# A change to a kernel

A Trainium2 kernel in Tile for eight cores. Each change is traced through the code before it is run; then its result is given, and at the end why.

## The inputs

From the reference program:

~~~python
D_MODEL = 1024
BATCH = 1
SEQ = 1024
DEPTH = 1
CHUNK = 64
EPS = 1e-6
D_MIX = D_MODEL
CONV_K = 4
SSD_HEADS = 8
SSD_HEAD_DIM = 64
SSD_DIM = SSD_HEADS * SSD_HEAD_DIM
SSD_GROUPS = 2
SSD_STATE = 128
SSD_CONV_DIM = SSD_DIM + 2 * SSD_GROUPS * SSD_STATE
ATT_HEADS = 4
ATT_KV_HEADS = 2
ATT_HEAD_DIM = 64
ATT_DIM = ATT_HEADS * ATT_HEAD_DIM
ATT_KV_DIM = ATT_KV_HEADS * ATT_HEAD_DIM
WINDOW = 128
WIN_CHUNKS = WINDOW // CHUNK
GDN_HEADS = 4
GDN_HEAD_K = 64
GDN_HEAD_V = 64
GDN_KDIM = GDN_HEADS * GDN_HEAD_K
GDN_DIM = GDN_HEADS * GDN_HEAD_V
GDN_CONV_DIM = 2 * GDN_KDIM + GDN_DIM
FF = ((8 * D_MODEL // 3 + 255) // 256) * 256
IN_SIZES = (ATT_DIM, ATT_KV_DIM, ATT_KV_DIM,
            SSD_DIM, SSD_CONV_DIM, SSD_HEADS,
            GDN_CONV_DIM, GDN_DIM, GDN_HEADS, GDN_HEADS)
IN_COLS = sum(IN_SIZES)
kernel_name = "hybrid_ssd_swa_gdn_sandwich_block"
_drawn_inputs = setup_float32
def setup_float32(seed: int = 0) -> dict:
    key = jax.random.key(0)
    ks = jax.random.split(key, 24)
    L = DEPTH
    def nrm(k, shape, scale):
        return jax.random.normal(k, shape, jnp.float32) * scale
    def gain(k, shape):
        return 1.0 + 0.05 * jax.random.normal(k, shape, jnp.float32)
    def dt_bias_init(k, shape):
        u = jax.random.uniform(k, shape, jnp.float32, math.log(1e-3), math.log(1e-1))
        dtv = jnp.exp(u)
        return dtv + jnp.log(-jnp.expm1(-dtv))
    def a_log_init(k, shape):
        return jnp.log(jax.random.uniform(k, shape, jnp.float32, 1.0, 16.0))
    return {
        "x": nrm(ks[0], (BATCH, SEQ, D_MODEL), 1.0),
        "pre_mix_norm": gain(ks[1], (L, D_MODEL)),
        "post_mix_norm": gain(ks[2], (L, D_MODEL)),
        "pre_ffn_norm": gain(ks[3], (L, D_MODEL)),
        "post_ffn_norm": gain(ks[4], (L, D_MODEL)),
        "w_in": nrm(ks[5], (L, D_MODEL, IN_COLS), D_MODEL ** -0.5),
        "w_out": nrm(ks[6], (L, D_MIX, D_MODEL), D_MIX ** -0.5),
        "attn_sinks": nrm(ks[7], (L, ATT_HEADS), 0.5),
        "ssd_conv_w": nrm(ks[8], (L, CONV_K, SSD_CONV_DIM), CONV_K ** -0.5),
        "ssd_conv_b": nrm(ks[9], (L, SSD_CONV_DIM), 0.01),
        "ssd_dt_bias": dt_bias_init(ks[10], (L, SSD_HEADS)),
        "ssd_A_log": a_log_init(ks[11], (L, SSD_HEADS)),
        "ssd_D": 1.0 + 0.1 * jax.random.normal(ks[12], (L, SSD_HEADS), jnp.float32),
        "ssd_norm_w": gain(ks[13], (L, SSD_DIM)),
        "gdn_conv_w": nrm(ks[14], (L, CONV_K, GDN_CONV_DIM), CONV_K ** -0.5),
        "gdn_dt_bias": dt_bias_init(ks[15], (L, GDN_HEADS)),
        "gdn_A_log": a_log_init(ks[16], (L, GDN_HEADS)),
        "gdn_norm_w": gain(ks[17], (L, GDN_HEAD_V)),
        "ffn_w_gate": nrm(ks[18], (L, D_MODEL, FF), D_MODEL ** -0.5),
        "ffn_w_up": nrm(ks[19], (L, D_MODEL, FF), D_MODEL ** -0.5),
        "ffn_w_down": nrm(ks[20], (L, FF, D_MODEL), FF ** -0.5),
    }
def setup_float32(seed=0):
    import zlib
    import numpy as np
    out = dict(_drawn_inputs(seed))
    spreads = {}
    factors = {'attn_sinks': 64.0,
     'ssd_conv_b': 5.464,
     'gdn_dt_bias': 34.68,
     'gdn_norm_w': 3.663,
     'gdn_A_log': 8.0}
    for name, (base, spread) in spreads.items():
        noise = np.random.default_rng([zlib.crc32(name.encode()), seed]).standard_normal(out[name].shape)
        drawn = base * np.exp(spread * noise) if base else spread * noise
        out[name] = __import__('jax').numpy.asarray(drawn.astype(out[name].dtype))
    for name, factor in factors.items():
        out[name] = (out[name] * factor).astype(out[name].dtype)
    return out
def setup_inputs():
    return {k: jnp.asarray(v).astype(jnp.bfloat16) for k, v in setup_float32(0).items()}
~~~

## The kernel

This version passes the check below. Parts that the changes do not touch are left out, as marked.

~~~python
import numpy as np
import ml_dtypes
import concourse.bass as bass
import concourse.tile as tile
from concourse import mybir
from concourse.replica_groups import PhysicalAddress, get_dma_mask_from_physical, logical_to_physical_core_id
BF = mybir.dt.bfloat16
F32 = mybir.dt.float32
ACT = mybir.ActivationFunctionType
ALU = mybir.AluOpType
AX = mybir.AxisListType
EPS = 1e-6
NEG = -30000.0
GROUPS = [list(range(8))]
NK = 8
FF = 2816
NF = FF // 128
def input_shard_spec():
    return {}
def _tables():
    i = np.arange(128)
    cols = []
# ... lines 23 to 51 left out
NCST = 6 * 128 + 7 * 64
def kernel(tc: tile.TileContext, ins: dict, outs: list) -> None:
# ... lines 54 to 60 left out
    V, S, G, PE = nc.vector, nc.scalar, nc.gpsimd, nc.tensor
    from contextlib import ExitStack
    with ExitStack() as es:
        P = es.enter_context(tc.sbuf_pool(name="pers", bufs=1))
        PSP = es.enter_context(tc.psum_pool(name="ps", bufs=1))
        cnt = [0]
        PSB = {"ps": 4, "gz": 4}
        def ps(shape, dt=F32, tag="ps"):
            cnt[0] += 1
            return PSP.tile(shape, dt, tag=tag, name=f"ps{cnt[0]}", bufs=PSB[tag])
        def T(shape, dt=BF, name=None, tag=None, bufs=1):
            cnt[0] += 1
            return P.tile(shape, dt, name=f"{name or 't'}_{cnt[0]}", tag=tag or name or f"t{cnt[0]}", bufs=bufs)
        def slot(name):
            return T([128, 8192], name=name, tag="ring", bufs=5)
        es.enter_context(tc.manual_schedule(engines={mybir.EngineType.PE, mybir.EngineType.Activation, mybir.EngineType.DVE, mybir.EngineType.SP}))
# ... lines 77 to 79 left out
        g1z = wg1[:, 6144:8192].rearrange("p (k c) -> p k c", k=8)
# ... lines 81 to 112 left out
        nc.sync.dma_start(out=cst[:, 768:NCST], in_=const_d[:, 768:NCST])
        ws1 = slot("ws1")
        s1 = ws1[:, 0:8192].rearrange("p (k c) -> p k c", k=8)
        nc.sync.dma_start(out=s1[:, :, 512:768], in_=win[:, :, 1536:1792])
        nc.sync.dma_start(out=g1[:, :, 0:256], in_=win[:, :, 2056:2312])
        nc.sync.dma_start(out=s1[:, :, 0:512], in_=win[:, :, 1024:1536])
        nc.sync.dma_start(out=s1[:, :, 768:1024], in_=win[:, :, 1792:2048])
        nc.sync.dma_start(out=g1z, in_=win[:, :, 2824:3080])
        V.memset(prb[:], 0.0)
        nc.sync.dma_start(out=scl[:, 28:36], in_=ins["ssd_D"][0, :].partition_broadcast(128))
        nc.sync.dma_start(out=scl[:, 24:28], in_=ins["attn_sinks"][0, :].partition_broadcast(128))
        wa1 = slot("wa1")
        a1 = wa1[:, 0:8192].rearrange("p (k c) -> p k c", k=8)
        for j in range(2):
            for g in range(2):
                nc.sync.dma_start(out=a1[:, :, j * 128 + g * 64:j * 128 + g * 64 + 64], in_=win[:, :, (2 * g + j) * 64:(2 * g + j) * 64 + 64])
        nc.sync.dma_start(out=a1[:, :, 256:512], in_=win[:, :, 256:512])
        nc.sync.dma_start(out=a1[:, :, 512:1024], in_=win[:, :, 512:1024])
        attb = T([128, 1024], name="attb")
        nc.sync.dma_start(out=attb[:], in_=bias_d[bass.ds(sp_pid, 1), :, :].rearrange("a p f -> (a p) f"))
        nc.sync.dma_start(out=prb[32:40, :], in_=ins["pre_ffn_norm"][0, :].rearrange("(a b) -> a b", b=128))
        nc.sync.dma_start(out=prb[40:44, :], in_=ins["ssd_norm_w"][0, :].rearrange("(a b) -> a b", b=128))
        nc.sync.dma_start(out=prb[44:45, 0:64], in_=ins["gdn_norm_w"][:, :])
        nc.sync.dma_start(out=prb[44:45, 64:128], in_=ins["gdn_norm_w"][:, :])
        pmb = T([128, 1024], name="pmb")
        nc.sync.dma_start(out=pmb[:], in_=ins["post_mix_norm"][0, :].partition_broadcast(128))
        wo_ = slot("wout")
        wout = wo_[:, 0:8192].rearrange("p (k c) -> p k c", k=8)
        wod = ins["w_out"][0].rearrange("(k p) c -> p k c", p=128)
        for k in range(0, 8, 4):
            nc.sync.dma_start(out=wout[:, k:k + 4, :], in_=wod[:, k:k + 4, :])
        wgd = ins["ffn_w_gate"][0].rearrange("(k p) c -> p k c", p=128)
        wud = ins["ffn_w_up"][0].rearrange("(k p) c -> p k c", p=128)
        wdd = ins["ffn_w_down"][0].rearrange("(k p) c -> p k c", p=128)
        gu, wd = [], []
        def load_gu(i):
            n = min(512, FF - i * 512)
            t = slot(f"gu{i}")
            tg = t[:, 0:8 * n].rearrange("p (k c) -> p k c", k=8)
            tu = t[:, 8 * n:16 * n].rearrange("p (k c) -> p k c", k=8)
            for k in range(0, 8, 4):
                nc.sync.dma_start(out=tg[:, k:k + 4, :], in_=wgd[:, k:k + 4, i * 512:i * 512 + n])
                nc.sync.dma_start(out=tu[:, k:k + 4, :], in_=wud[:, k:k + 4, i * 512:i * 512 + n])
            gu.append((tg, tu, n))
        def load_wd(i):
            n = min(8, NF - i * 8)
            t = slot(f"wd{i}")
            td = t[:, 0:n * 1024].rearrange("p (k c) -> p k c", k=n)
            for k in range(0, n, 2):
                nc.sync.dma_start(out=td[:, k:k + 2, :], in_=wdd[:, i * 8 + k:i * 8 + k + 2, :])
            wd.append(td)
        ident = cst[:, 0:128]
        identh = cst[:, 128:256]
        mgt = cst[:, 256:384]
        mle = cst[:, 384:512]
        ones = cst[:, 512:640]
        negm = cst[:, 640:768]
        def lvl(k):
            return cst[:, 768 + k * 64: 832 + k * 64]
# ... lines 172 to 180 left out
        v_pid = nc.vector.partition_id()
        nc.gpsimd.dma_start(out=cbr[0:1, :], in_=ins["ssd_conv_b"][:, :])
        def rsqrt(dst, src, scale, tmp):
            S.activation(tmp, src, ACT.Ln, scale=scale, bias=epsb[:, 0:1])
            return S.activation(dst, tmp, ACT.Exp, scale=-0.5)
        def warm(pw, n):
            for _ in range(n):
                PE.matmul(pw[:], lhsT=wz[:, 0:128], rhs=wz[:], start=True, stop=True)
        ssq = T([128, 2], F32, name="ssq")
        rst = T([128, 2], F32, name="rst")
        lnv = T([128, 2], F32, name="lnv")
        hTo = T([128, NK, 256], name="hTo")
# ... lines 193 to 197 left out
        pw = ps([128, 512], tag="gz")
        warm(pw, 4)
        pst0 = ps([128, 128], BF, tag="gz")
# ... lines 201 to 205 left out
        def diag_v(n):
            for _ in range(n):
                i, b = kd.pop(0)
                V.tensor_scalar(dgg[:, i, b, :], identh, pwg[:, i, b:b + 1], None, op0=ALU.mult)
        def diag_p(d, w_, b):
            G.tensor_tensor(d[:, :, b, :], idb, w_[:, :, b:b + 1].to_broadcast([128, 4, 128]), op=ALU.mult)
# ... lines 212 to 223 left out
        def xT(i, hf):
            pt = ps([128, 4, 128])
            xx = (xp, xo)[i]
            for k in range(4):
                kk = hf * 4 + k
                PE.matmul(pt[:, k, :], lhsT=xx[:, kk * 128:(kk + 1) * 128], rhs=dr[i][:], start=True, stop=True)
            return pt
        def pmw(hf, n):
            return prmT[:, 24 + hf * 4:28 + hf * 4].unsqueeze(2).to_broadcast([128, 4, n])
# ... lines 233 to 253 left out
        pg = {}
        def gproj(lo, js=(0, 1), tag="gz"):
            if 0 in js:
                pg[lo] = ps([128, 2, 131], tag=tag)
            for j in js:
                c = gcol[lo + j]
                for k in range(NK):
                    PE.matmul(pg[lo][:, j, :], lhsT=g1[:, k, c:c + 128], rhs=hTo[:, k, 125:256], start=(k == 0), stop=(k == NK - 1))
# ... lines 262 to 289 left out
        def decay_rr(lo):
            r2 = T([128, 2, 4, 128], name="rr", bufs=2)
            for z, eng in ((1, G), (0, V if lo == 8 else G)):
                eng.tensor_tensor(r2[:, z], mle.unsqueeze(1).to_broadcast([128, 4, 128]),
                                  dah[:, z, lo:lo + 4].unsqueeze(2).to_broadcast([128, 4, 128]), op=ALU.mult)
            rrt[lo] = r2
        def decay_pe(lo):
            pe = ps([128, 4, 128])
            for z in range(2):
                PE.matmul(pe[:], lhsT=mgt, rhs=rrt[lo][:, z], start=(z == 0), stop=(z == 1))
            return pe
        decay_rr(8)
        gq = T([128, 4, 128], name="gq")
        gv = T([128, 2, 128], name="gv")
        pc, th = {}, {}
        def gconv_e(lo):
            S.copy(gT[:, lo:lo + 2, :], pg[lo][:])
        def gconv_a(lo):
            pc[lo] = ps([128, 2, 128])
            for t in (lo, lo + 1):
                blk = gcol[t] // 128
                for i in range(4):
                    PE.matmul(pc[lo][:, t - lo, :], lhsT=dgg[:, i, blk, :], rhs=gT[:, t, i:i + 128], start=(i == 0), stop=(i == 3))
        def gconv_t(lo):
            th[lo] = T([128, 2, 128], F32, name="th", bufs=3)
            S.activation(th[lo][:], pc[lo][:], ACT.Tanh)
        def gconv_m(lo, dst):
            V.scalar_tensor_tensor(dst, th[lo][:], 1.0, pc[lo][:], op0=ALU.add, op1=ALU.mult)
        beta = T([128, 4], F32, name="beta")
# ... lines 319 to 322 left out
        TP = [T([128, 640], name=f"TP{hf}") for hf in range(2)]
# ... lines 324 to 333 left out
        srun = T([128, 8, 64], F32, name="srun")
# ... lines 335 to 342 left out
        pn = ps([128, 4], tag="gz")
        for t in range(2):
            PE.matmul(pn[:, t * 2:t * 2 + 2], lhsT=sq[:, t, :], rhs=hsel[:], start=True, stop=True)
        pcs = ps([128, 3, 12], tag="gz")
# ... lines 347 to 349 left out
        pst1 = ps([128, 128], BF, tag="gz")
        PE.transpose(pst1[:], prs[:], ident)
        gproj(4)
        AN = T([128, 4, 128], name="AN")
# ... lines 354 to 374 left out
        for b in (4, 5, 0, 1, 2, 3, 6, 7):
            diag_p(dgs, pws, b)
        def bc4(a):
            return a.unsqueeze(2).to_broadcast([128, 4, 64])
        def bc8(a):
            return a.unsqueeze(2).to_broadcast([128, 8, 64])
        sT = T([128, 8, 131], name="sT")
        sxb = T([128, 8, 128], name="sxb")
        sx, sB, sC = sxb[:, 0:4], sxb[:, 4:6], sxb[:, 6:8]
        Es = T([128, 8, 128], name="Es")
# ... lines 385 to 391 left out
        qet = T([128, 4, 64], name="qet")
# ... lines 393 to 396 left out
        pp, sc, pE = {}, {}, {}
        def ps_a(lo, j):
            if j == 0:
                pp[lo] = ps([128, 2, 131])
            t = lo + j
            for k in range(NK):
                PE.matmul(pp[lo][:, j, :], lhsT=s1[:, k, t * 128:t * 128 + 128], rhs=hTo[:, k, 125:256], start=(k == 0), stop=(k == NK - 1))
        def ps_e(lo, eng):
            (S.copy if eng is S else V.tensor_copy)(sT[:, lo:lo + 2, :], pp[lo][:])
        def ps_c(lo):
            sc[lo] = ps([128, 2, 128])
            for j in range(2):
                t = lo + j
                PE.matmul(sc[lo][:, j, :], lhsT=cbr[:, t * 128:t * 128 + 128], rhs=hrow[:], start=True, stop=False)
                for i in range(4):
                    PE.matmul(sc[lo][:, j, :], lhsT=dgs[:, i, t, :], rhs=sT[:, t, i:i + 128], start=False, stop=(i == 3))
        def ps_t(lo):
            th[lo] = T([128, 2, 128], F32, name="th", bufs=3)
            S.activation(th[lo][:], sc[lo][:], ACT.Tanh)
        def ps_m(lo):
            V.scalar_tensor_tensor(sxb[:, lo:lo + 2, :], th[lo][:], 1.0, sc[lo][:], op0=ALU.add, op1=ALU.mult)
        hold = {}
        def st_kv_T():
            hold["pkq"] = ps([128, 4, 128], BF)
            for t in range(2):
                PE.transpose(hold["pkq"][:, t, :], gq[:, t, :], ident)
                PE.transpose(hold["pkq"][:, 2 + t, :], gv[:, t, :], ident)
        def st_kv_e():
            S.copy(kqv[:, 0:8], hold["pkq"][:].rearrange("p t (h d) -> p (t h) d", h=2))
        def st_kv_s():
            V.tensor_scalar(ngeg[:], ex[:, 0, 8:12], -1.0, None, op0=ALU.mult)
            V.tensor_tensor(nk[:], ns[:, 0:4], rn[:, 0:4], op=ALU.mult)
            V.tensor_tensor(br[:], beta[:], rn[:, 0:4], op=ALU.mult)
            V.tensor_tensor(kdsc[:], rn[:, 0:4], ex[:, 1, 8:12], op=ALU.mult)
        def st_kv_g():
            G.tensor_tensor(rwv[:, :, 0:64], kqv[:, 0:4, :], bc4(ngeg[:]), op=ALU.mult)
            G.tensor_tensor(rwv[:, :, 64:128], kqv[:, 4:8, :], bc4(nk[:]), op=ALU.mult)
            G.tensor_tensor(kdt[:], kqv[:, 0:4, :], bc4(kdsc[:]), op=ALU.mult)
            for par in range(2):
                sl = slice(par * 64, par * 64 + 64)
                G.tensor_tensor(gI[sl], cst[sl, par * 64:par * 64 + 64].unsqueeze(1).to_broadcast([64, 2, 64]),
                                ex[sl, 2, 8:12].rearrange("p (t a) -> p t a", a=2)[:, :, par:par + 1].to_broadcast([64, 2, 64]), op=ALU.mult)
        def st_q_T():
            hold["pq"] = ps([128, 2, 128], BF)
            for t in range(2):
                PE.transpose(hold["pq"][:, t, :], gq[:, 2 + t, :], ident)
        def st_q_e():
            S.copy(kqv[:, 8:12], hold["pq"][:].rearrange("p t (h d) -> p (t h) d", h=2))
        def st_E(lo):
            pE[lo] = decay_pe(lo)
        def st_Ee(lo):
            S.activation(Es[:, lo:lo + 4, :], pE[lo][:], ACT.Exp)
        def st_T(lo):
            if lo == 4:
                hold["ptb"] = ps([128, 2, 128], BF)
                for t in range(2):
                    PE.transpose(hold["ptb"][:, t, :], sB[:, t, :], ident)
            else:
                hold[lo] = ps([128, 2, 128], BF)
                for t in range(2):
                    PE.transpose(hold[lo][:, t, :], sx[:, lo + t, :], ident)
        def st_Te(lo):
            if lo == 4:
                S.copy(Bt[:], hold["ptb"][:])
            else:
                S.copy(xt_[:, lo * 2:lo * 2 + 4, :], hold[lo][:].rearrange("p t (h d) -> p (t h) d", h=2))
        def st_x(lo):
            h = slice(lo * 2, lo * 2 + 4)
            G.tensor_tensor(xdt[:, h, :], xt_[:, h, :], bc4(sp[:, h]), op=ALU.mult)
            G.tensor_tensor(xdec[:, h, :], xdt[:, h, :], bc4(ex[:, 1, h]), op=ALU.mult)
        def st_state():
            hold["pst"] = ps([128, 2, 256])
            for g in range(2):
                PE.matmul(hold["pst"][:, g, :], lhsT=Bt[:, g, :], rhs=xdec[:, g * 4:g * 4 + 4, :], start=True, stop=True)
        def st_state_e():
            S.copy(ssend[:, :, 0:64], hold["pst"][:].rearrange("p g (h d) -> p (g h) d", h=4))
# ... lines 473 to 477 left out
        def st_ssend():
            with tc.collective(replica_groups=GROUPS, shared_outs=[srecv32[:]], sems=1, stream="s") as cc:
                (recv,) = cc.sems
                inc = cc.remote_dma_broadcast_einops(srecv32[:], ssend32[:], remote_sem=recv, rearrange="R P S F -> S P R F")
                cc.wait_inc(recv, inc, acquire=[srecv32[:]])
        def ss_pref(c):
            if c == 0:
                V.tensor_copy(srun[:, 1, :], srecv[:, 0, 0:64])
            else:
                V.scalar_tensor_tensor(srun[:, c + 1, :], srun[:, c, :], srecv32[:, c, 32:33], srecv[:, c, 0:64], op0=ALU.mult, op1=ALU.add)
        def ss_ent():
            S.copy(ent[:], srun[:])
            with tc.collective(replica_groups=GROUPS, shared_outs=[Pv8[:]], sems=1, stream="s2") as cc:
                (recv,) = cc.sems
                inc = cc.remote_dma_broadcast_einops(Pv8[:], ent[:], remote_sem=recv, rearrange="R P S F -> S P R F")
                cc.wait_inc(recv, inc, acquire=[Pv8[:]])
        szs = T([128, 512], name="szs")
        szg = T([128, 256], name="szg")
        mix = T([128, 1024], name="mix")
        mixT = T([128, NK, 128], name="mixT")
        def z_p(nm, w_, lo, n, ks):
            if ks[0] == 0:
                hold[nm] = ps([128, 512])
            for k in ks:
                PE.matmul(hold[nm][:, 0:n], lhsT=hTo[:, k, 128:256], rhs=w_[:, k, lo:lo + n], start=(k == 0), stop=(k == NK - 1))
        def z_t(nm, n):
            hold[nm + "t"] = T([128, 512], F32, name="f2k", bufs=3)
            S.activation(hold[nm + "t"][:, 0:n], hold[nm][:, 0:n], ACT.Tanh, scale=0.5)
        def z_m(nm, dst, n):
            V.scalar_tensor_tensor(dst[:], hold[nm + "t"][:, 0:n], 1.0, hold[nm][:, 0:n], op0=ALU.add, op1=ALU.mult)
        G.memset(srun[:, 0, :], 0.0)
# ... lines 509 to 525 left out
        ]
        def fill(n=1):
            for _ in range(n):
                if stages:
                    for f in stages.pop(0):
                        f()
        def nb_(ap, b, half):
            return ap.rearrange("p (n t b) -> p n t b", t=2, b=b)[:, :, half, :]
        def cp(ap, b):
            return ap.rearrange("p (n b) -> p n b", b=b)
        for k in range(7):
# ... lines 537 to 539 left out
                pz = ps([128, 3, 128], tag="gz")
# ... lines 541 to 548 left out
            for hf in range(2):
                Z = Zall[:, k, hf * 256:hf * 256 + 256]
# ... lines 551 to 554 left out
            for hf in range(2):
                pz = bank[hf]
                Z = Zall[:, k, hf * 256:hf * 256 + 256]
# ... lines 558 to 564 left out
            for hf in range(2):
# ... lines 566 to 568 left out
                V.tensor_tensor(nb_(Pm[hf], b, 1), cp(pz[:, 1, :], b), nb_(Pm[hf], b, 1), op=ALU.add)
            fill()
        WU = T([128, 2, 4, 64], name="WU")
        gsend32 = T([128, 128], F32, name="gsend")
        gsend = gsend32[:].bitcast(BF)
        gsM = gsend[:, 0:128].rearrange("p (t d) -> p t d", t=2)
        gsN = gsend[:, 128:256].rearrange("p (t d) -> p t d", t=2)
        pmn = ps([128, 2, 2, 64], tag="gz")
        for t in range(2):
            pwu = ps([128, 2, 128], tag="gz")
            for c in range(2):
                PE.matmul(pwu[:, c, :], lhsT=Pm[t][:, c * 128:c * 128 + 128], rhs=rwv[:, 2 * t + c, :], start=True, stop=True)
            V.tensor_tensor(WU[:, :, 2 * t:2 * t + 2, :], pwu[:].rearrange("p c (a d) -> p a c d", a=2),
                            br[:, 2 * t:2 * t + 2].unsqueeze(1).unsqueeze(3).to_broadcast([128, 2, 2, 64]), op=ALU.mult)
        fill(1)
        for t in range(2):
            for par in range(2):
                hh, o_ = 2 * t + par, par * 64
                PE.matmul(pmn[o_:o_ + 64, t, 0, :], lhsT=WU[:, 0, hh, :], rhs=kdt[:, hh, :], start=True, stop=True)
                PE.matmul(pmn[o_:o_ + 64, t, 1, :], lhsT=kdt[:, hh, :], rhs=WU[:, 1, hh, :], start=True, stop=True)
        V.tensor_tensor(gsM, pmn[:, :, 0, :], gI[:], op=ALU.add)
        V.tensor_copy(gsN, pmn[:, :, 1, :])
        grecv32 = T([128, 8, 128], F32, name="grecv")
        grecv = grecv32[:].rearrange("p c f -> p (c f)").bitcast(BF).rearrange("p (c f) -> p c f", c=8)
        with tc.collective(replica_groups=GROUPS, shared_outs=[grecv32[:]], sems=1, stream="g") as cc:
            (recv,) = cc.sems
            inc = cc.remote_dma_broadcast_einops(grecv32[:], gsend32[:], remote_sem=recv, repeat="R p f -> S p R f")
            cc.wait_inc(recv, inc, acquire=[grecv32[:]])
        pq = ps([128, 2, 128])
        for j in range(2):
            for k in range(NK):
                PE.matmul(pq[:, j, :], lhsT=a1[:, k, j * 128:j * 128 + 128], rhs=hTo[:, k, 128:256], start=(k == 0), stop=(k == NK - 1))
        fill(99)
        st_state()
        st_state_e()
        st_ssend()
        ps_e(6, S)
        gate = T([1, 24], F32, name="gate")
        nc.sync.dma_start(out=gate[:, 0:8], in_=gsend32[0:1, 120:128])
        nc.sync.dma_start(out=gate[:, 8:16], in_=ssend32[0:1, 7, 16:24])
        load_gu(0)
        qsb = T([128, 2, 128], name="qsb")
        S.mul(qsb[:], pq[:], 0.125)
        pk = ps([128, 256])
        for k in range(NK):
            PE.matmul(pk[:], lhsT=a1[:, k, 256:384], rhs=hTo[:, k, :], start=(k == 0), stop=(k == NK - 1))
        ksb = T([128, 256], name="ksb")
        S.copy(ksb[:], pk[:])
        V.tensor_tensor(sq[:, 2:4], gq[:, 2:4], gq[:, 2:4], op=ALU.mult)
        G.tensor_tensor(Eg[:], Eg[:], mle.unsqueeze(1).to_broadcast([128, 4, 128]), op=ALU.mult)
        ps_c(6)
        ps_t(6)
        st_q_T()
        pn2 = ps([128, 4], tag="gz")
        for t in range(2):
            PE.matmul(pn2[:, t * 2:t * 2 + 2], lhsT=sq[:, 2 + t, :], rhs=hsel[:], start=True, stop=True)
        V.tensor_scalar(ns[:, 4:8], pn2[:], EPS, None, op0=ALU.add)
        ps_m(6)
        st_q_e()
        G.tensor_tensor(qet[:], kqv[:, 8:12, :], bc4(ex[:, 0, 8:12]), op=ALU.mult)
        G.tensor_tensor(rn[:, 4:8], ns[:, 4:8], mhalf[:], op=ALU.pow)
        pv = ps([128, 2, 128])
        for t in range(2):
            for k in range(NK):
                PE.matmul(pv[:, t, :], lhsT=hTo[:, k, t * 128:(t + 1) * 128], rhs=a1[:, k, 384:512], start=(k == 0), stop=(k == NK - 1))
        vsb = T([128, 2, 128], name="vsb")
        S.copy(vsb[:], pv[:])
        st_E(4)
        st_Ee(4)
        pbc = ps([128, 2, 128], tag="gz")
        for g in range(2):
            PE.matmul(pbc[:, g, :], lhsT=sB[:, g, :], rhs=sC[:, g, :], start=True, stop=True)
        scr = T([128, 7168], name="dg")
        def sb(lo, n, dt=BF):
            a = scr[:, lo:lo + n]
            return a.bitcast(F32) if dt == F32 else a
        MT = sb(0, 1024).rearrange("p (h c) -> p h c", h=8)
        ysz = sb(1024, 1024, F32)
        eas = sb(2048, 1024, F32)
        pbm = sb(3072, 256).rearrange("p (g c) -> p g c", g=2)
        pbs = sb(3328, 256).rearrange("p (g c) -> p g c", g=2)
        g_ = sb(6144, 512)
        scz = T([128, 3584], name="Zall")
        def sz(lo, n, dt=BF):
            a = scz[:, lo:lo + n]
            return a.bitcast(F32) if dt == F32 else a
        QK = sz(0, 512).rearrange("p (h c) -> p h c", h=4)
        qw = sz(512, 512).rearrange("p (h c) -> p h c", h=4)
        S.copy(pbs, pbc[:])
        G.tensor_tensor(pbm, pbs, mle.unsqueeze(1).to_broadcast([128, 2, 128]), op=ALU.mult)
        for g in range(2):
            G.tensor_tensor(MT[:, g * 4:g * 4 + 4, :], pbm[:, g, :].unsqueeze(1).to_broadcast([128, 4, 128]), Es[:, g * 4:g * 4 + 4, :], op=ALU.mult)
        pqw = ps([128, 4, 128], BF, tag="gz")
        for t in range(2):
            PE.transpose(pqw[:, 2 + t, :], WU[:, 0, 2 * t:2 * t + 2, :].rearrange("p h d -> p (h d)"), ident)
        for t in range(2):
            PE.transpose(pqw[:, t, :], qet[:, 2 * t:2 * t + 2, :].rearrange("p h d -> p (h d)"), ident)
        pss = []
        def at_s(g):
            p_ = ps([128, 2, 256])
            PE.matmul(p_[:].rearrange("p j k -> p (j k)"), lhsT=ident, rhs=attb[:, g * 512:g * 512 + 512], start=True, stop=False)
            for j in range(2):
                PE.matmul(p_[:, j, :], lhsT=qsb[g * 64:g * 64 + 64, j, :], rhs=ksb[g * 64:g * 64 + 64, :], start=False, stop=(j == 1))
            pss.append(p_)
        pqk = []
        def st_qk(par):
            pqk.append(ps([128, 2, 128], tag="gz"))
            for t in range(2):
                PE.matmul(pqk[par][:, t, :], lhsT=gq[par * 64:par * 64 + 64, t, :], rhs=gq[par * 64:par * 64 + 64, 2 + t, :], start=True, stop=True)
        def st_qkm(par):
            for t in range(2):
                hh = 2 * t + par
                V.scalar_tensor_tensor(QK[:, hh, :], pqk[par][:, t, :], rn[:, hh:hh + 1], Eg[:, hh, :], op0=ALU.mult, op1=ALU.mult)
        mx = T([128, 4], F32, name="mx")
        nmx = T([128, 4], F32, name="nmx")
        es_ = T([128, 4], F32, name="es_")
        den = T([128, 4], F32, name="den")
        psb = T([128, 4, 256], name="xp")
        def at_mx(g):
            V.tensor_reduce(mx[:, 2 * g:2 * g + 2], pss[g][:], axis=AX.X, op=ALU.max)
        def at_nm():
            V.tensor_tensor(mx[:], mx[:], scl[:, 24:28], op=ALU.max)
            V.tensor_scalar(nmx[:], mx[:], -1.0, None, op0=ALU.mult)
            V.tensor_tensor(es_[:], scl[:, 24:28], mx[:], op=ALU.subtract)
        def at_exp(h):
            S.activation(psb[:, h, :], pss[h // 2][:, h % 2, :], ACT.Exp, bias=nmx[:, h:h + 1], accum_out=den[:, h:h + 1])
        pTT = T([128, 8, 128], name="junk")
        def at_T():
            hold["ptp"] = ps([128, 8, 128], BF)
            for h in range(4):
                for t in range(2):
                    PE.transpose(hold["ptp"][:, h * 2 + t, :], psb[:, h, t * 128:(t + 1) * 128], ident)
        def at_Te(e, sl):
            (S.copy if e is S else V.tensor_copy)(pTT[:, sl], hold["ptp"][:, sl])
        def at_o():
            hold["po"] = ps([128, 4, 64])
            for h in range(4):
                g = h // 2
                for t in range(2):
                    PE.matmul(hold["po"][:, h, :], lhsT=pTT[:, h * 2 + t, :], rhs=vsb[:, t, g * 64:g * 64 + 64], start=(t == 0), stop=(t == 1))
        def at_m():
            V.tensor_tensor(den[:], den[:], es_[:], op=ALU.add)
            V.reciprocal(den[:], den[:])
            V.tensor_tensor(mix[:, 0:256].rearrange("p (h d) -> p h d", h=4), hold["po"][:],
                            den[:].unsqueeze(2).to_broadcast([128, 4, 64]), op=ALU.mult)
        def at_mT():
            hold["pmt0"] = ps([128, 2, 128], BF)
            for k in range(2):
                PE.transpose(hold["pmt0"][:, k, :], mix[:, k * 128:(k + 1) * 128], ident)
        def at_mTe():
            S.copy(mixT[:, 0:2, :], hold["pmt0"][:])
        xD = sz(1024, 512).rearrange("p (h d) -> p h d", h=8)
        G.tensor_tensor(xD, xt_[:], bc8(scl[:, 28:36]), op=ALU.mult)
        prbT = T([128, 48], F32, name="prbT")
        def ss_yd():
            hold["pyd"] = ps([128, 8, 64])
            for hh in range(8):
                PE.matmul(hold["pyd"][:, hh, :], lhsT=MT[:, hh, :], rhs=xdt[:, hh, :], start=True, stop=False)
                PE.matmul(hold["pyd"][:, hh, :], lhsT=ident, rhs=xD[:, hh, :], start=False, stop=True)
        def ss_ys():
            V.tensor_tensor(ysz, hold["pyd"][:].rearrange("p a b -> p (a b)"), szs[:], op=ALU.mult)
        def ss_ga():
            G.tensor_tensor(eas.rearrange("p (h d) -> p h d", h=8), szs[:].rearrange("p (h d) -> p h d", h=8), bc8(ex[:, 0, 0:8]), op=ALU.mult)
        def ss_yo():
            hold["pyo"] = ps([128, 2, 256])
            for g in range(2):
                PE.matmul(hold["pyo"][:, g, :], lhsT=sC[:, g, :], rhs=Pv[:, g * 256:g * 256 + 256], start=True, stop=True)
# ... lines 736 to 741 left out
        def ss_g(g):
            sl = slice(g * 256, g * 256 + 256)
            V.tensor_tensor(yo[:, sl], hold["pyo"][:, g, :], eas[:, sl], op=ALU.mult)
            V.tensor_tensor(g_[:, sl], yo[:, sl], ysz[:, sl], op=ALU.add)
        def ss_q(g):
            sl = slice(g * 256, g * 256 + 256)
            S.activation(jk[:, sl], g_[:, sl], ACT.Square, accum_out=gssS[:, g:g + 1])
        def ss_r():
            rsqrt(grsS[:], gssS[:], 0.25 / 256, lnS[:])
        def ss_d():
            for g in range(2):
                V.tensor_scalar(drs[g][:], identh, grsS[:, g:g + 1], None, op0=ALU.mult)
        def ss_mT():
            hold["pmt1"] = ps([128, 4, 128])
            for k in range(4):
                PE.matmul(hold["pmt1"][:, k, :], lhsT=g_[:, k * 128:k * 128 + 128], rhs=drs[k // 2][:], start=True, stop=True)
        def ss_mTe():
            V.tensor_tensor(mixT[:, 2:4, :], hold["pmt1"][:, 0:2, :], prbT[:, 40:42].unsqueeze(2).to_broadcast([128, 2, 128]), op=ALU.mult)
            for k in (2, 3):
                S.activation(mixT[:, 2 + k, :], hold["pmt1"][:, k, :], ACT.Copy, scale=prbT[:, 40 + k:41 + k])
        RM = grecv[:, :, 0:128].rearrange("p c (t d) -> p c t d", t=2)
        RN = grecv[:, :, 128:256].rearrange("p c (t d) -> p c t d", t=2)
        Sall = sz(1536, 1024).rearrange("p (c d) -> p c d", c=8)
        V.memset(Sall[:, 0, :], 0.0)
        rq8 = T([128, 4], F32, name="rq8")
        rq64 = T([128, 4], F32, name="rq64")
        for c in range(7):
            ss_pref(c)
        ss_ent()
        V.tensor_copy(Sall[:, 1, :].rearrange("p (t d) -> p t d", t=2), RN[:, 0])
        def scan(c):
            pS = ps([128, 2, 64], tag="gz")
            for hh in range(4):
                o_, t = (hh % 2) * 64, hh // 2
                PE.matmul(pS[o_:o_ + 64, t, :], lhsT=RM[o_:o_ + 64, c, t, :], rhs=Sall[o_:o_ + 64, c, t * 64:t * 64 + 64], start=True, stop=True)
            V.tensor_tensor(Sall[:, c + 1, :].rearrange("p (t d) -> p t d", t=2), pS[:], RN[:, c], op=ALU.add)
        scan(1)
        at_s(0)
        scan(2)
        at_s(1)
        at_mx(0)
        scan(3)
        z_p("zs", a1, 512, 512, range(0, 3))
        at_mx(1)
        scan(4)
        at_nm()
        V.tensor_copy(qw, pqw[:])
        z_p("zs", a1, 512, 512, range(3, 6))
        at_exp(0)
        at_exp(1)
        scan(5)
        st_qk(0)
        st_qkm(0)
        z_p("zs", a1, 512, 512, range(6, 8))
        at_exp(2)
        at_exp(3)
        scan(6)
        st_qk(1)
        Sb = T([128, 2, 64], name="Sb")
        V.tensor_copy(Sb[:], Sall[:, bass.ds(v_pid, 1), :].rearrange("p a (t d) -> p (a t) d", t=2))
        st_qkm(1)
        V.tensor_scalar(rq8[:], rn[:, 4:8], 0.0625, None, op0=ALU.mult)
        V.scalar_tensor_tensor(rq64[:], rq8[:], 4.0 / 64, rq8[:], op0=ALU.mult, op1=ALU.mult)
        z_p("zg", g1z, 0, 256, range(0, 8))
        z_t("zs", 512)
        z_t("zg", 256)
        S.activation(es_[:], es_[:], ACT.Exp)
        nc.sync.dma_start(out=gate[:, 16:24], in_=srun[0:1, 7, 0:8])
        S.preload_act_table_set("natural_log_exp_and_others")
        for i in range(1, 4):
            load_gu(i)
        vn = T([128, 4, 64], name="vn")
        gss = T([128, 4], F32, name="gss")
        grs = T([128, 4], F32, name="grs")
        lng = T([128, 4], F32, name="lng")
        o2 = sz(2560, 512, F32).rearrange("p (t a e) -> p t a e", t=2, a=2)
        og = sz(3072, 512, F32).rearrange("p (t a e) -> p t a e", t=2, a=2)
        pvn = [ps([128, 2, 64], tag="gz") for _ in range(2)]
        for t in range(2):
            for par in range(2):
                o_ = par * 64
                PE.matmul(pvn[par][:, t, :], lhsT=qw[o_:o_ + 64, 2 + t, :], rhs=Sb[o_:o_ + 64, t, :], start=True, stop=True)
        for par in range(2):
            V.tensor_tensor(vn[:].rearrange("p (t a) d -> p t a d", a=2)[:, :, par, :], pvn[par][:],
                            WU[:, 1].rearrange("p (t a) d -> p t a d", a=2)[:, :, par, :], op=ALU.add)
        z_m("zg", szg, 256)
        at_T()
        at_Te(S, slice(0, 4))
        pog = [ps([128, 2, 64], tag="gz") for _ in range(2)]
        for par in range(2):
            o_ = par * 64
            for t in range(2):
                PE.matmul(pog[par][:, t, :], lhsT=qw[o_:o_ + 64, t, :], rhs=Sb[o_:o_ + 64, t, :], start=True, stop=False)
                PE.matmul(pog[par][:, t, :], lhsT=QK[:, 2 * t + par, :], rhs=vn[:, 2 * t + par, :], start=False, stop=True)
        z_m("zs", szs, 512)
        ss_ga()
        at_Te(S, slice(4, 8))
        szg4 = szg[:].rearrange("p (t a e) -> p t a e", t=2, a=2)
        for par in range(2):
            S.activation(o2[:, :, par, :], pog[par][:], ACT.Square)
            V.tensor_tensor(og[:, :, par, :], pog[par][:], szg4[:, :, par, :], op=ALU.mult)
        at_o()
        ss_yd()
        V.tensor_reduce(gss[:], o2.rearrange("p t a e -> p (t a) e"), axis=AX.X, op=ALU.add)
        V.tensor_tensor(gss[:], gss[:], rq64[:], op=ALU.mult)
        rsqrt(grs[:], gss[:], 1.0, lng[:])
        at_m()
        pstb = ps([128, 128], BF, tag="gz")
        PE.transpose(pstb[:], prb[:], ident)
        at_mT()
        at_mTe()
        ss_yo()
        V.tensor_tensor(grs[:], grs[:], rq8[:], op=ALU.mult)
        V.tensor_tensor(mix[:, 768:1024].rearrange("p (h e) -> p h e", h=4), og.rearrange("p t a e -> p (t a) e"), bc4(grs[:]), op=ALU.mult)
        V.tensor_copy(prbT[:], pstb[:, 0:48])
        ss_ys()
        ss_g(0)
        ss_q(0)
        ss_g(1)
        ss_q(1)
        ss_r()
        pa = [ps([128, 512], tag="gz") for _ in range(2)]
        def oproj(ns_, ks, last=False):
            for n in ns_:
                for k in ks:
                    PE.matmul(pa[n][:], lhsT=mixT[:, k, :], rhs=wout[:, k, n * 512:n * 512 + 512], start=(k == 0), stop=(last and k == ks[-1]))
        pmt2 = ps([128, 2, 128], BF)
        for k in range(2):
            PE.transpose(pmt2[:, k, :], mix[:, (6 + k) * 128:(7 + k) * 128], ident)
        S.activation(mixT[:, 6:8, :], pmt2[:], ACT.Copy, scale=prbT[:, 44:45])
        pww = ps([128, 512])
        oproj([0, 1], [0, 1])
        oproj([0, 1], [6, 7])
        warm(pww, 3)
        ss_d()
        ss_mT()
        ss_mTe()
        oproj([0], [2, 3, 4, 5], True)
        oproj([1], [2, 3, 4, 5], True)
        load_gu(4)
        t2 = T([128, 1024], name="t2")
        s2 = T([128, 8], F32, name="s2")
        q2 = T([128, 8], F32, name="q2")
        jk2 = T([128, 1024], name="junk")
        jk3 = T([128, 1024], name="mix")
        for n in range(2):
            sl = slice(n * 512, n * 512 + 512)
            S.activation(jk2[:, sl], pa[n][:], ACT.Square, accum_out=s2[:, n:n + 1])
            V.tensor_tensor(t2[:, sl], pa[n][:], pmb[:, sl], op=ALU.mult)
            if n == 0:
                V.tensor_scalar(q2[:, 0:1], s2[:, 0:1], 1.0 / 1024, EPS, op0=ALU.mult, op1=ALU.add)
            else:
                S.activation(q2[:, 1:2], s2[:, 1:2], ACT.Ln, scale=1.0 / 1024, bias=q2[:, 0:1])
                S.activation(q2[:, 2:3], q2[:, 1:2], ACT.Exp, scale=-0.5)
            V.scalar_tensor_tensor(jk3[:, sl], t2[:, sl], 1.0, xo[:, sl], op0=ALU.mult, op1=ALU.mult, accum_out=s2[:, 2 + n:3 + n])
            S.activation(jk2[:, sl], t2[:, sl], ACT.Square, accum_out=s2[:, 4 + n:5 + n])
# ... lines 898 to 950 left out
        pf = [ps([128, 512], tag="gz") for _ in range(2)]
# ... lines 952 to 986 left out
~~~

## The check

Each version is built for the chip and then run in the instruction-level simulator with its race detector on. The run must end, and the outputs must be finite and agree with the reference within bounds. A version can fail by a data race, a semaphore race, a deadlock, NaN or inf, wrong values, a read of memory that it has not written, or a refusal by the build. The simulator fills memory that was never written with NaN and refuses most reads of bytes that still belong to an earlier tile. Tile gives a tile its slot at its first write; tiles of one tag take their slots in the order in which the code first writes them, while other ready work may be reordered; a deadlock over slots is found when the kernel is built.

## Change 1, to the kernel above

~~~diff
--- before.py
+++ after.py
@@ -135,25 +135,25 @@
         nc.sync.dma_start(out=prb[44:45, 0:64], in_=ins["gdn_norm_w"][:, :])
         nc.sync.dma_start(out=prb[44:45, 64:128], in_=ins["gdn_norm_w"][:, :])
         pmb = T([128, 1024], name="pmb")
-        nc.sync.dma_start(out=pmb[:], in_=ins["post_mix_norm"][0, :].partition_broadcast(128))
         wo_ = slot("wout")
         wout = wo_[:, 0:8192].rearrange("p (k c) -> p k c", k=8)
         wod = ins["w_out"][0].rearrange("(k p) c -> p k c", p=128)
-        for k in range(0, 8, 4):
-            nc.sync.dma_start(out=wout[:, k:k + 4, :], in_=wod[:, k:k + 4, :])
+        nc.sync.dma_start(out=wout[:, 0:4, :], in_=wod[:, 0:4, :])
         wgd = ins["ffn_w_gate"][0].rearrange("(k p) c -> p k c", p=128)
         wud = ins["ffn_w_up"][0].rearrange("(k p) c -> p k c", p=128)
         wdd = ins["ffn_w_down"][0].rearrange("(k p) c -> p k c", p=128)
         gu, wd = [], []
-        def load_gu(i):
+        def load_gu(i, part=None):
             n = min(512, FF - i * 512)
-            t = slot(f"gu{i}")
-            tg = t[:, 0:8 * n].rearrange("p (k c) -> p k c", k=8)
-            tu = t[:, 8 * n:16 * n].rearrange("p (k c) -> p k c", k=8)
-            for k in range(0, 8, 4):
-                nc.sync.dma_start(out=tg[:, k:k + 4, :], in_=wgd[:, k:k + 4, i * 512:i * 512 + n])
-                nc.sync.dma_start(out=tu[:, k:k + 4, :], in_=wud[:, k:k + 4, i * 512:i * 512 + n])
-            gu.append((tg, tu, n))
+            if part in (None, 0):
+                t = slot(f"gu{i}")
+                tg = t[:, 0:8 * n].rearrange("p (k c) -> p k c", k=8)
+                tu = t[:, 8 * n:16 * n].rearrange("p (k c) -> p k c", k=8)
+                gu.append((tg, tu, n))
+            tg, tu, n = gu[i]
+            todo = [(d, s_, k) for k in range(0, 8, 4) for d, s_ in ((tg, wgd), (tu, wud))]
+            for d, s_, k in (todo if part is None else todo[:1] if part == 0 else todo[1:]):
+                nc.sync.dma_start(out=d[:, k:k + 4, :], in_=s_[:, k:k + 4, i * 512:i * 512 + n])
         def load_wd(i):
             n = min(8, NF - i * 8)
             t = slot(f"wd{i}")
@@ -161,6 +161,8 @@
             for k in range(0, n, 2):
                 nc.sync.dma_start(out=td[:, k:k + 2, :], in_=wdd[:, i * 8 + k:i * 8 + k + 2, :])
             wd.append(td)
+        load_gu(0, 0)
+        nc.sync.dma_start(out=pmb[:], in_=ins["post_mix_norm"][0, :].partition_broadcast(128))
         ident = cst[:, 0:128]
         identh = cst[:, 128:256]
         mgt = cst[:, 256:384]
@@ -594,26 +596,20 @@
             (recv,) = cc.sems
             inc = cc.remote_dma_broadcast_einops(grecv32[:], gsend32[:], remote_sem=recv, repeat="R p f -> S p R f")
             cc.wait_inc(recv, inc, acquire=[grecv32[:]])
-        pq = ps([128, 2, 128])
-        for j in range(2):
-            for k in range(NK):
-                PE.matmul(pq[:, j, :], lhsT=a1[:, k, j * 128:j * 128 + 128], rhs=hTo[:, k, 128:256], start=(k == 0), stop=(k == NK - 1))
-        fill(99)
+        gconv_t(2)
+        gconv_m(2, gq[:, 2:4, :])
+        z_p("zs", a1, 512, 512, range(0, 4))
         st_state()
         st_state_e()
         st_ssend()
+        ps_a(6, 1)
         ps_e(6, S)
         gate = T([1, 24], F32, name="gate")
         nc.sync.dma_start(out=gate[:, 0:8], in_=gsend32[0:1, 120:128])
         nc.sync.dma_start(out=gate[:, 8:16], in_=ssend32[0:1, 7, 16:24])
-        load_gu(0)
-        qsb = T([128, 2, 128], name="qsb")
-        S.mul(qsb[:], pq[:], 0.125)
-        pk = ps([128, 256])
-        for k in range(NK):
-            PE.matmul(pk[:], lhsT=a1[:, k, 256:384], rhs=hTo[:, k, :], start=(k == 0), stop=(k == NK - 1))
-        ksb = T([128, 256], name="ksb")
-        S.copy(ksb[:], pk[:])
+        nc.sync.dma_start(out=wout[:, 4:8, :], in_=wod[:, 4:8, :])
+        z_p("zs", a1, 512, 512, range(4, 8))
+        z_t("zs", 512)
         V.tensor_tensor(sq[:, 2:4], gq[:, 2:4], gq[:, 2:4], op=ALU.mult)
         G.tensor_tensor(Eg[:], Eg[:], mle.unsqueeze(1).to_broadcast([128, 4, 128]), op=ALU.mult)
         ps_c(6)
@@ -627,17 +623,9 @@
         st_q_e()
         G.tensor_tensor(qet[:], kqv[:, 8:12, :], bc4(ex[:, 0, 8:12]), op=ALU.mult)
         G.tensor_tensor(rn[:, 4:8], ns[:, 4:8], mhalf[:], op=ALU.pow)
-        pv = ps([128, 2, 128])
-        for t in range(2):
-            for k in range(NK):
-                PE.matmul(pv[:, t, :], lhsT=hTo[:, k, t * 128:(t + 1) * 128], rhs=a1[:, k, 384:512], start=(k == 0), stop=(k == NK - 1))
+        qsb = T([128, 2, 128], name="qsb")
+        ksb = T([128, 256], name="ksb")
         vsb = T([128, 2, 128], name="vsb")
-        S.copy(vsb[:], pv[:])
-        st_E(4)
-        st_Ee(4)
-        pbc = ps([128, 2, 128], tag="gz")
-        for g in range(2):
-            PE.matmul(pbc[:, g, :], lhsT=sB[:, g, :], rhs=sC[:, g, :], start=True, stop=True)
         scr = T([128, 7168], name="dg")
         def sb(lo, n, dt=BF):
             a = scr[:, lo:lo + n]
@@ -654,15 +642,6 @@
             return a.bitcast(F32) if dt == F32 else a
         QK = sz(0, 512).rearrange("p (h c) -> p h c", h=4)
         qw = sz(512, 512).rearrange("p (h c) -> p h c", h=4)
-        S.copy(pbs, pbc[:])
-        G.tensor_tensor(pbm, pbs, mle.unsqueeze(1).to_broadcast([128, 2, 128]), op=ALU.mult)
-        for g in range(2):
-            G.tensor_tensor(MT[:, g * 4:g * 4 + 4, :], pbm[:, g, :].unsqueeze(1).to_broadcast([128, 4, 128]), Es[:, g * 4:g * 4 + 4, :], op=ALU.mult)
-        pqw = ps([128, 4, 128], BF, tag="gz")
-        for t in range(2):
-            PE.transpose(pqw[:, 2 + t, :], WU[:, 0, 2 * t:2 * t + 2, :].rearrange("p h d -> p (h d)"), ident)
-        for t in range(2):
-            PE.transpose(pqw[:, t, :], qet[:, 2 * t:2 * t + 2, :].rearrange("p h d -> p (h d)"), ident)
         pss = []
         def at_s(g):
             p_ = ps([128, 2, 256])
@@ -759,15 +738,42 @@
             V.tensor_tensor(mixT[:, 2:4, :], hold["pmt1"][:, 0:2, :], prbT[:, 40:42].unsqueeze(2).to_broadcast([128, 2, 128]), op=ALU.mult)
             for k in (2, 3):
                 S.activation(mixT[:, 2 + k, :], hold["pmt1"][:, k, :], ACT.Copy, scale=prbT[:, 40 + k:41 + k])
+        def q_p(j):
+            if j == 0:
+                hold["aq"] = ps([128, 2, 128])
+            for k in range(NK):
+                PE.matmul(hold["aq"][:, j, :], lhsT=a1[:, k, j * 128:j * 128 + 128], rhs=hTo[:, k, 128:256], start=(k == 0), stop=(k == NK - 1))
+        def k_p(ks):
+            if ks[0] == 0:
+                hold["ak"] = ps([128, 256])
+            for k in ks:
+                PE.matmul(hold["ak"][:], lhsT=a1[:, k, 256:384], rhs=hTo[:, k, :], start=(k == 0), stop=(k == NK - 1))
+        def v_p(t):
+            if t == 0:
+                hold["av"] = ps([128, 2, 128])
+            for k in range(NK):
+                PE.matmul(hold["av"][:, t, :], lhsT=hTo[:, k, t * 128:(t + 1) * 128], rhs=a1[:, k, 384:512], start=(k == 0), stop=(k == NK - 1))
+        def cb():
+            pbc = ps([128, 2, 128], tag="gz")
+            for g in range(2):
+                PE.matmul(pbc[:, g, :], lhsT=sB[:, g, :], rhs=sC[:, g, :], start=True, stop=True)
+            S.copy(pbs, pbc[:])
+            G.tensor_tensor(pbm, pbs, mle.unsqueeze(1).to_broadcast([128, 2, 128]), op=ALU.mult)
+            for g in range(2):
+                G.tensor_tensor(MT[:, g * 4:g * 4 + 4, :], pbm[:, g, :].unsqueeze(1).to_broadcast([128, 4, 128]), Es[:, g * 4:g * 4 + 4, :], op=ALU.mult)
+        def qw_T():
+            hold["pqw"] = ps([128, 4, 128], BF, tag="gz")
+            pqw = hold["pqw"]
+            for t in range(2):
+                PE.transpose(pqw[:, 2 + t, :], WU[:, 0, 2 * t:2 * t + 2, :].rearrange("p h d -> p (h d)"), ident)
+            for t in range(2):
+                PE.transpose(pqw[:, t, :], qet[:, 2 * t:2 * t + 2, :].rearrange("p h d -> p (h d)"), ident)
         RM = grecv[:, :, 0:128].rearrange("p c (t d) -> p c t d", t=2)
         RN = grecv[:, :, 128:256].rearrange("p c (t d) -> p c t d", t=2)
         Sall = sz(1536, 1024).rearrange("p (c d) -> p c d", c=8)
         V.memset(Sall[:, 0, :], 0.0)
         rq8 = T([128, 4], F32, name="rq8")
         rq64 = T([128, 4], F32, name="rq64")
-        for c in range(7):
-            ss_pref(c)
-        ss_ent()
         V.tensor_copy(Sall[:, 1, :].rearrange("p (t d) -> p t d", t=2), RN[:, 0])
         def scan(c):
             pS = ps([128, 2, 64], tag="gz")
@@ -776,40 +782,42 @@
                 PE.matmul(pS[o_:o_ + 64, t, :], lhsT=RM[o_:o_ + 64, c, t, :], rhs=Sall[o_:o_ + 64, c, t * 64:t * 64 + 64], start=True, stop=True)
             V.tensor_tensor(Sall[:, c + 1, :].rearrange("p (t d) -> p t d", t=2), pS[:], RN[:, c], op=ALU.add)
         scan(1)
-        at_s(0)
+        z_p("zg", g1z, 0, 256, range(0, 4))
         scan(2)
-        at_s(1)
-        at_mx(0)
+        z_m("zs", szs, 512)
+        z_p("zg", g1z, 0, 256, range(4, 8))
+        z_t("zg", 256)
+        S.preload_act_table_set("natural_log_exp_and_others")
         scan(3)
-        z_p("zs", a1, 512, 512, range(0, 3))
-        at_mx(1)
+        ss_pref(0)
+        ss_pref(1)
+        st_E(4)
+        st_Ee(4)
         scan(4)
-        at_nm()
-        V.tensor_copy(qw, pqw[:])
-        z_p("zs", a1, 512, 512, range(3, 6))
-        at_exp(0)
-        at_exp(1)
+        ss_pref(2)
+        ss_pref(3)
+        ss_pref(4)
+        cb()
+        qw_T()
         scan(5)
+        V.tensor_copy(qw, hold["pqw"][:])
+        ss_pref(5)
+        ss_pref(6)
+        ss_ent()
+        nc.sync.dma_start(out=gate[:, 16:24], in_=srun[0:1, 7, 0:8])
+        load_gu(0, 1)
+        for i in range(1, 4):
+            load_gu(i)
+        ss_ga()
         st_qk(0)
-        st_qkm(0)
-        z_p("zs", a1, 512, 512, range(6, 8))
-        at_exp(2)
-        at_exp(3)
         scan(6)
         st_qk(1)
         Sb = T([128, 2, 64], name="Sb")
         V.tensor_copy(Sb[:], Sall[:, bass.ds(v_pid, 1), :].rearrange("p a (t d) -> p (a t) d", t=2))
-        st_qkm(1)
+        q_p(0)
         V.tensor_scalar(rq8[:], rn[:, 4:8], 0.0625, None, op0=ALU.mult)
         V.scalar_tensor_tensor(rq64[:], rq8[:], 4.0 / 64, rq8[:], op0=ALU.mult, op1=ALU.mult)
-        z_p("zg", g1z, 0, 256, range(0, 8))
-        z_t("zs", 512)
-        z_t("zg", 256)
-        S.activation(es_[:], es_[:], ACT.Exp)
-        nc.sync.dma_start(out=gate[:, 16:24], in_=srun[0:1, 7, 0:8])
-        S.preload_act_table_set("natural_log_exp_and_others")
-        for i in range(1, 4):
-            load_gu(i)
+        st_qkm(0)
         vn = T([128, 4, 64], name="vn")
         gss = T([128, 4], F32, name="gss")
         grs = T([128, 4], F32, name="grs")
@@ -824,35 +832,33 @@
         for par in range(2):
             V.tensor_tensor(vn[:].rearrange("p (t a) d -> p t a d", a=2)[:, :, par, :], pvn[par][:],
                             WU[:, 1].rearrange("p (t a) d -> p t a d", a=2)[:, :, par, :], op=ALU.add)
+        st_qkm(1)
         z_m("zg", szg, 256)
-        at_T()
-        at_Te(S, slice(0, 4))
+        q_p(1)
+        S.mul(qsb[:], hold["aq"][:], 0.125)
         pog = [ps([128, 2, 64], tag="gz") for _ in range(2)]
         for par in range(2):
             o_ = par * 64
             for t in range(2):
                 PE.matmul(pog[par][:, t, :], lhsT=qw[o_:o_ + 64, t, :], rhs=Sb[o_:o_ + 64, t, :], start=True, stop=False)
                 PE.matmul(pog[par][:, t, :], lhsT=QK[:, 2 * t + par, :], rhs=vn[:, 2 * t + par, :], start=False, stop=True)
-        z_m("zs", szs, 512)
-        ss_ga()
-        at_Te(S, slice(4, 8))
         szg4 = szg[:].rearrange("p (t a e) -> p t a e", t=2, a=2)
         for par in range(2):
             S.activation(o2[:, :, par, :], pog[par][:], ACT.Square)
             V.tensor_tensor(og[:, :, par, :], pog[par][:], szg4[:, :, par, :], op=ALU.mult)
-        at_o()
-        ss_yd()
+        k_p(range(0, 8))
+        S.copy(ksb[:], hold["ak"][:])
         V.tensor_reduce(gss[:], o2.rearrange("p t a e -> p (t a) e"), axis=AX.X, op=ALU.add)
         V.tensor_tensor(gss[:], gss[:], rq64[:], op=ALU.mult)
         rsqrt(grs[:], gss[:], 1.0, lng[:])
-        at_m()
+        at_s(0)
+        ss_yo()
+        at_s(1)
+        ss_yd()
+        V.tensor_tensor(grs[:], grs[:], rq8[:], op=ALU.mult)
+        V.tensor_tensor(mix[:, 768:1024].rearrange("p (h e) -> p h e", h=4), og.rearrange("p t a e -> p (t a) e"), bc4(grs[:]), op=ALU.mult)
         pstb = ps([128, 128], BF, tag="gz")
         PE.transpose(pstb[:], prb[:], ident)
-        at_mT()
-        at_mTe()
-        ss_yo()
-        V.tensor_tensor(grs[:], grs[:], rq8[:], op=ALU.mult)
-        V.tensor_tensor(mix[:, 768:1024].rearrange("p (h e) -> p h e", h=4), og.rearrange("p t a e -> p (t a) e"), bc4(grs[:]), op=ALU.mult)
         V.tensor_copy(prbT[:], pstb[:, 0:48])
         ss_ys()
         ss_g(0)
@@ -860,24 +866,41 @@
         ss_g(1)
         ss_q(1)
         ss_r()
-        pa = [ps([128, 512], tag="gz") for _ in range(2)]
-        def oproj(ns_, ks, last=False):
-            for n in ns_:
-                for k in ks:
-                    PE.matmul(pa[n][:], lhsT=mixT[:, k, :], rhs=wout[:, k, n * 512:n * 512 + 512], start=(k == 0), stop=(last and k == ks[-1]))
-        pmt2 = ps([128, 2, 128], BF)
+        ss_d()
+        at_mx(0)
+        at_mx(1)
+        at_nm()
+        pmt2 = ps([128, 2, 128], BF, tag="gz")
         for k in range(2):
             PE.transpose(pmt2[:, k, :], mix[:, (6 + k) * 128:(7 + k) * 128], ident)
         S.activation(mixT[:, 6:8, :], pmt2[:], ACT.Copy, scale=prbT[:, 44:45])
-        pww = ps([128, 512])
-        oproj([0, 1], [0, 1])
+        for h in range(4):
+            at_exp(h)
+        S.activation(es_[:], es_[:], ACT.Exp)
+        v_p(0)
+        v_p(1)
+        V.tensor_copy(vsb[:], hold["av"][:])
+        pa = [ps([128, 512], tag="gz") for _ in range(2)]
+        done = [0, 0]
+        def oproj(ns_, ks):
+            for n in ns_:
+                for k in ks:
+                    PE.matmul(pa[n][:], lhsT=mixT[:, k, :], rhs=wout[:, k, n * 512:n * 512 + 512], start=(done[n] == 0), stop=(done[n] == 7))
+                    done[n] += 1
         oproj([0, 1], [6, 7])
-        warm(pww, 3)
-        ss_d()
         ss_mT()
         ss_mTe()
-        oproj([0], [2, 3, 4, 5], True)
-        oproj([1], [2, 3, 4, 5], True)
+        at_T()
+        at_Te(S, slice(0, 4))
+        at_Te(V, slice(4, 8))
+        oproj([0, 1], [2, 3, 4, 5])
+        at_o()
+        at_m()
+        at_mT()
+        at_mTe()
+        oproj([0], [0, 1])
+        oproj([1], [0, 1])
+        pww = ps([128, 512])
         load_gu(4)
         t2 = T([128, 1024], name="t2")
         s2 = T([128, 8], F32, name="s2")
~~~

### Trace

1. Hunks in order.
   - pmb's load moves. `wout[:, 0:4]` loads early and `4:8` later.
   - `load_gu` gains `part`, and `load_gu(0, 0)` issues one chunk early (tag ring).
   - After the g collective, `fill(99)` and the q, k projections go. `gconv_t(2)`, `gconv_m(2)`, `ps_a(6, 1)` and a split zs projection come in.
   - v, `st_E(4)`, pbc/MT and pqw leave their places.
   - New helpers q_p, k_p, v_p, cb and qw_T appear.
   - The scan section is re-interleaved, with `ss_pref`/`ss_ent` moved into it and `load_gu(1..3)` moved before the a1 reads of q_p, k_p and v_p.
   - Attention moves behind the GDN output. `oproj` counts with `done`, and the warm-up into pww goes.

2. `load_gu` control flow. Call (0,0) has n=512, appends gu[0] and issues `todo[:1]`, which is tg k=0:4. Call (0,1) skips the allocation, takes `tg, tu, n = gu[0]` and issues the other three chunks. Calls 1 to 3 append at index i and then read gu[i]. Together the four chunks of gu0 cover k 0:8 of tg and tu once each. The loads of `wout` cover 0:4 and 4:8, and every oproj comes after both in code. No unwritten weight results.

3. Ring slots (5). The printed first writes are wg1, ws1, wa1, wout, then gu0, which takes the fifth slot. gu1, gu2 and gu3 then want the slots of wg1, ws1 and wa1. The last g1z reader, `z_p("zg", g1z, 0, 256, range(4, 8))`, and the last s1 reader, `ps_a(6, 1)`, both precede `load_gu(1)`. wa1 still has readers after `load_gu(3)`: q_p, k_p and v_p.

4. Is gu3 a deadlock or an overwrite? A tile's release depends on all its accessors, so gu3's first DMA waits for `v_p(1)`. SP is in manual order, so it stalls there. The last SP work ahead is `gate[:, 16:24]`, gu0, gu1 and gu2; the next visible SP work is `load_gu(4)`, which itself needs wout after oproj. What does PE need before `v_p(1)`? hTo, a1, scores, Pv and prb, none loaded by an SP instruction printed after gu3. PE therefore reaches v_p, wa1 is released and SP resumes. The cycle does not close, and no overwrite occurs.

5. `fill(99)` removed. Fifteen fills run: fourteen in the k loop (two per pass) and one after WU. The stage list is in the left-out lines 509 to 525, so which stages remained cannot be read. The new lines supply gconv_t/gconv_m of tile 2 (writing `gq[:, 2:4, :]`, which sq and st_q_T read) and the second half of pp[6], which `ps_e(6, S)` reads. Running one twice would be harmless as to values: ps_a restarts its own columns with start=True. This stays the place the print cannot fully settle; it gives no finding.

6. PSUM "ps", 4 slots. At the worst early point pc[2], pp[6], zs and pst are live, which is four. pc[2] frees at gconv_m, pst at st_state_e and pp[6] at ps_e, all before sc[6] is first written by `ps_c(6)`. Then pq frees at st_q_e and sc[6] at ps_m. zs and zg overlap as two; zs frees at `z_m("zs")`, zg at `z_m("zg")`. pE[4], aq and ak each free before the next peak.

7. Late "ps" peak: at_s(0), pyo, at_s(1) and pyd make four, with zg, aq and ak already consumed. The fifth is av. Before it is needed V runs `ss_ys`, which frees pyd, without depending on av. Then pmt1, ptp, po and pmt0 each have their reader directly after. pww has no printed write any more; its first write, if any, is in the left-out lines.

8. "gz", 4 slots. pqw frees at `V.tensor_copy(qw, ...)` after scan(5). pqk0 is live over scan(6), then pqk1, pvn0 and pvn1 are needed. Does V free pqk0 in time? `st_qkm(0)` stands before the vn additions on V and needs no pvn, so yes. While `st_qkm(1)` waits behind vn, the live set is pqk1, pvn0, pvn1 and pog0; pog1 gets a slot after the first vn addition. No cycle. pstb, pmt2, pa0 and pa1 are at most four, and the pogs are already read.

9. Queue cycles among PE, S and V at the new end.
   - S runs Square twice, the ksb copy, Ln/Exp for grs, ss_q, ss_r, the pmt2 copy and at_exp.
   - V runs og, gss, grs, mix, prbT, ss_ys, ss_g, ss_d, at_mx, at_nm and vsb.
   - PE runs k_p, at_s(0), ss_yo, at_s(1), ss_yd, pstb, pmt2, v_p.
   - at_s needs qsb and ksb from S, whose inputs are earlier PE work. prbT needs pstb, which needs no later V work. at_exp needs at_nm, which needs ss_d, which needs ss_r, already earlier on S. Every edge points backward.

10. PSUM accumulation. `done` for n=0 runs k=6 (done 0, start), 7, then 2,3,4,5 (done 2..5), then 0 and 1, where done=7 gives stop. The same holds for n=1 in its own bank. Split z_p groups keep a bank to themselves, so other groups' starts cannot clear their bits. In pp[6], slice 0 is complete before slice 1's start clears the bank's bits. The Trainium skill's PSUM page says clearing touches bits, not data, so slice 0 stays intact.

11. Moved values.
    - szs is written by `z_m("zs")` after scan(2), before ss_ga and ss_ys.
    - Es[4:8] is written by st_Ee(4) before cb multiplies; MT before ss_yd.
    - scr (tag dg) is first written after `ps_c(6)`, the last printed dgs read.
    - qw is written before pvn; QK for both parities before pog, whose PE reads wait on them.
    - es_ is computed in at_nm and exponentiated after at_exp, before at_m adds it.
    - vsb is copied before at_o; prbT before the scaled pmt2 and pmt1 copies.
    - jk2 (junk) and jk3 (mix) come after at_o and at_mT.

12. Engine legality. G touches only SBUF: pbm reads pbs, not pbc, and ss_ga reads szs and ex. `at_Te(V, ...)` reads BF16 PSUM on VectorE, which the Trainium skill's PSUM page allows, and writes SBUF. `V.tensor_copy(vsb, av)` has one PSUM input. Activation functions may switch sets after the preload; the Trainium skill's ScalarE page has the back end load a set where one is needed.

13. Collectives. The g and s sends are issued before V blocks on either receive. st_state needs Bt and xdec, with no wait on grecv. `ss_ent` follows ss_pref(6) in code, and its S copy reads the `srun` that V's ss_pref calls write. On all eight cores each of these sends is issued ahead of the waits for its own arrivals, so no cross-core circle appears.

14. Weighing. No printed line gives a fault. The riskiest new access is gu3's write into wa1's slot ahead of q_p, k_p and v_p in code; it is closed by the release depending on every a1 reader and by SP having nothing those readers need behind it. The residue is the unseen stage list. The forecast is a pass.

Verdict before the run: it passes the check (chance of passing: 77 in 100).

### Result

The version passed the check.

## Why change 1 passed

A near version read memory that it had not written, or went out of bounds:

~~~text
concourse.bass_interp.WorkerFailure: Worker process crashed during simulation: 1 (exit code 1), 2 (exit code 1), 3 (exit code 1), 4 (exit code 1), 5 (exit code 1), 6 (exit code 1), 7 (exit code 1), 8 (exit code 1)
Worker 1 raised RuntimeError: Attempt to read data for sbuf tensor mx_160_857 (id: 112) accessed memory that's uninitialized
(The other workers' errors are in this exception's `raised`, and on stderr.)
~~~

From that version to this one:

~~~diff
--- before.py
+++ after.py
@@ -788,5 +788,4 @@
         z_p("zg", g1z, 0, 256, range(4, 8))
         z_t("zg", 256)
-        S.activation(es_[:], mx[:], ACT.Copy)
         S.preload_act_table_set("natural_log_exp_and_others")
         scan(3)
~~~

The point that the near version tests is the order of the small softmax tiles. The change takes `at_mx(0)`, `at_mx(1)` and `at_nm()` out of the scan section and issues them after `ss_d()`. Until then nothing printed writes `mx` or `es_`.

The new code keeps the chain intact. The two `at_mx` calls write columns 0:2 and 2:4 of `mx`, and `at_nm()` then forms `mx`, `nmx` and `es_`. The four `at_exp` calls read `nmx`, `S.activation(es_[:], es_[:], ACT.Exp)` follows, and `at_m()` reads `es_` last.

The near version differed by one line, `S.activation(es_[:], mx[:], ACT.Copy)`, placed between `z_t("zg", 256)` and the table preload. That read comes before both `at_mx` calls, so no earlier writer exists for it to wait on. The message names `mx_160_857` as uninitialized. The message names only the tensor; the reader follows from the diff, since that line is the sole difference.

The rule comes from the check and the message: an activation's read of float bytes never written is refused. In the kernel before the change, `at_mx` and `at_nm` ran in the scan section, ahead of the old `es_` exponential. The ring is closed too: gu3 takes wa1's slot only after `v_p(1)`.

On a chip. No chip run of this version is shown, and a pass in the simulator leaves that open.

The trace in hindsight. The forecast was right. Steps 4, 8 and 9 decided it: gu3 waits for `v_p(1)` with nothing that the readers need behind it on SP, four gz banks suffice, and the PE, S and V edges point backward.

Step 9 lists `at_mx` and `at_nm` on V and says that `at_exp` needs `at_nm`, and step 11 places the `es_` exponential after `at_nm`. Neither asks who first writes `mx`, the tile on which the near version failed.

Step 5 rested on the left-out stage list and on a guess that a repeated stage is harmless; step 6's early peak leans on the same list. The pass settles that no needed stage was lost with `fill(99)`, and that slots sufficed when the kernel was built.

To carry over. When a reduction and its followers move later past other engines' work, list every access of each small tile they produce (`mx`, `nmx`, `es_`) and confirm that, before each read in code order, the earlier writes together cover all the columns it reads.
